# A change to a kernel

A Trainium2 kernel in raw Bass. Each change is traced through the code before it is run; then its result is given, and at the end why.

## The inputs

From the reference program:

~~~python
D_MODEL = 1024
BATCH = 1
SEQ = 256
DEPTH = 1
A_HEADS = 8
A_HEAD_DIM = 64
A_WIDTH = A_HEADS * A_HEAD_DIM
IDX_HEADS = 4
IDX_DIM = 64
TOPK_MAX = 256
B_HEADS = 8
B_NOPE_DIM = 64
B_ROPE_DIM = 32
B_QK_DIM = B_NOPE_DIM + B_ROPE_DIM
B_V_DIM = 64
B_WIDTH = B_HEADS * B_V_DIM
Q_LORA = 256
KV_LORA = 128
ROPE_THETA = 10000.0
REL_BUCKETS = 32
REL_MAX_DIST = 128
N_BRANCHES = 2
D_FF = 4 * D_MODEL
Q_BLOCK = 128
EPS = 1e-6
NEG_INF = -1e30
IN_SIZES = (A_WIDTH, A_HEAD_DIM, A_HEAD_DIM, IDX_HEADS * IDX_DIM, IDX_DIM, IDX_HEADS,
            Q_LORA, KV_LORA, B_ROPE_DIM, N_BRANCHES * D_MODEL)
D_IN = sum(IN_SIZES)
DEPTH_2 = 2
N_MIXERS = 2
N_HEADS = 16
HEAD_DIM = 64
ATTN_WIDTH = N_HEADS * HEAD_DIM
A_KV_HEADS = 2
A_WINDOW = 128
B_KV_HEADS = 2
CMP_BLOCK = 32
CMP_STRIDE = 16
CMP_HIDDEN = 256
SEL_BLOCK = 64
SEL_TOPK = 16
SEL_LOCAL = 2
B_WINDOW = 512
REL_MAX_DIST_2 = 1024
D_FF_2 = -(-(8 * D_MODEL) // (3 * 256)) * 256
BLOCK_Q = 128
SEL_QCHUNK = 64
RMS_EPS = 1e-6
def setup_inputs(seed=0):
    out = dict(first_inputs(seed))
    for name, value in second_inputs(seed + 1).items():
        if name != "x":
            out[name + "_2"] = value
    return out
def setup_inputs(seed=0):
    import zlib
    import numpy as np
    out = dict(_drawn_inputs(seed))
    spreads = {}
    factors = {'b_gate': 8.0,
     'q_latent_norm_g': 8.0,
     'kv_latent_norm_g': 8.0,
     'mlp_norm_g': 3.018,
     'attn_norm_2': 3.616,
     'a_b_qkv_2': 4.778,
     'a_sinks_2': 4.181,
     'b_cmp_pos_2': 4.162}
    for name, (base, spread) in spreads.items():
        noise = np.random.default_rng([zlib.crc32(name.encode()), seed]).standard_normal(out[name].shape)
        drawn = base * np.exp(spread * noise) if base else spread * noise
        out[name] = jnp.asarray(drawn.astype(out[name].dtype))
    for name, factor in factors.items():
        out[name] = (out[name] * factor).astype(out[name].dtype)
    return out
~~~

## The kernel

This version passes the check below. Parts that the changes do not touch are left out, as marked.

~~~python
import math
from contextlib import ExitStack
import numpy as np
import concourse.bass as bass
from concourse import mybir
from concourse.alu_op_type import AluOpType as ALU
F32 = mybir.dt.float32
F32R = mybir.dt.float32r
BF16 = mybir.dt.bfloat16
I32 = mybir.dt.int32
ACT = mybir.ActivationFunctionType
AX = mybir.AxisListType
P = 128
T = 256
NT = T // P
D = 1024
KC = D // P
HD = 64
# ... lines 19 to 29 left out
EPS = 1e-6
# ... lines 31 to 38 left out
COL = {}
_at = 0
for _n, _k in VECS:
    COL[_n] = _at
# ... lines 43 to 81 left out
    slots, tiles, stage = [], [], {}
# ... lines 83 to 87 left out
        stage[name] = (len(slots), len(tiles))
    def plain(w, layer, kc0, kc, c0, cols, cuts=None):
# ... lines 90 to 130 left out
    for layer in range(2):
# ... lines 132 to 152 left out
SLOTS, TILES, STAGE = weight_slots()
def area(work, at, *shape):
    n = int(np.prod(shape))
    ap = work[:, at:at + n]
    names = "abcd"[:len(shape)]
    if len(shape) == 1:
        return ap
    return ap.rearrange(f"p ({' '.join(names)}) -> p {' '.join(names)}",
                        **{k: v for k, v in zip(names[1:], shape[1:])})
def build_program(nc, A, out):
    ctx = ExitStack()
    with ctx:
        def sb(name, shape, dt=F32, where=ctx):
            return where.enter_context(nc.sbuf_tensor(name, shape, dt))
        def sem(name):
            return ctx.enter_context(nc.semaphore(name))
# ... lines 169 to 173 left out
        bigc = area(big, 0, KC, T)
# ... lines 175 to 178 left out
        hh = sb("hh", [P, KC, T], F32R)
        hl = sb("hl", [P, KC, T], F32R)
        ident = sb("ident_sb", [P, P])
        ones = sb("ones", [P, P])
        cols = sb("cols", [P, NVEC + 32])
# ... lines 184 to 186 left out
        var = sb("var", [P, T])
        rstd = sb("rstd", [P, T])
        rtmp = sb("rtmp", [P, T])
# ... lines 190 to 213 left out
        eps = sb("eps_col", [P, 1])
# ... lines 215 to 220 stand in the diff
        s1.close()
# ... lines 222 to 251 left out
        qs = sb("qs", [P, 16, T], F32R, where=s6)
        kh = sb("kh", [P, 2, 2, T], F32R, where=s6)
# ... lines 254 to 279 left out
        vT = area(work, 20352, 4, T)
# ... lines 281 to 294 left out
        c_tmp = area(work, 21888, 3, 4 * 2 * NC)
# ... lines 296 to 301 stand in the diff
        consts = sem("consts_loaded")
# ... lines 303 to 307 left out
        hi_done = sem("tile_hi_done")
# ... lines 309 to 314 stand in the diff
        eps_in = sem("eps_written")
        pool_ready = sem("pool_constants")
        x_done = sem("x_chunk_done")
        x_part = sem("x_chunk_with_first_half")
        q_hi = sem("query_or_key_hi_done")
# ... lines 320 to 325 stand in the diff
        norm_done = sem("normalised")
        hh_done = sem("h_hi_done")
        h_done = sem("h_pair_done")
# ... lines 329 to 331 left out
        ev_act = sem("evacuated_by_act")
# ... lines 333 to 394 left out
        UNITS = []
# ... lines 396 to 414 left out
        for g in range(2):
            for w in range(2):
                for t in range(NT):
                    u = dict(name=("slc", "win")[w], t=t, nk=P * (t + 1), scale=HD ** -0.5, branch=1 + w, g=g,
# ... lines 419 to 421 left out
                             bias=lambda h, t=t, g=g: bias2[:, 8 * g + h, P * (1 - t):T])
                    u["first"] = w == 0
                    UNITS.append(u)
        for g in range(2):
            for t in range(NT):
                UNITS.append(dict(name="cmp", t=t, nk=NC, scale=HD ** -0.5, branch=0, g=g, first=False, y=4 * g,
# ... lines 428 to 430 left out
                                  bias=lambda h, t=t, g=g: biasC[:, t, :, 8 * g + h]))
# ... lines 432 to 449 left out
        def t_out(u, k):
            C, rows = (UNITS[u]["nk"] + P - 1) // P, min(P, UNITS[u]["nk"])
# ... lines 452 to 458 stand in the diff
               "ck", "cv", "xo1", "xo3"]
        ev = {n: (ev_act, i + 1) for i, n in enumerate(EVA)} | {n: (ev_dve, i + 1) for i, n in enumerate(EVD)}
        NORM = {}
        for i, n in enumerate(["attn", "mlp", "mid", "attn2_0", "ffn2_0", "attn2_1", "ffn2_1", "final"]):
            NORM[n] = i
        PAIR = {n: i for i, n in enumerate(n for n in NORM if n != "mid")}
        SUM_OF = {"mlp": "out", "mid": "ff2", "ffn2_0": "wo0", "attn2_1": "down0", "ffn2_1": "wo1", "final": "down1"}
        SUMMED = list(SUM_OF)
        SQ_AT, _n = {}, 0
# ... lines 468 to 481 stand in the diff
            H_AT[name], ND_AT[name] = _n, _m
            _n += 8 if name in LATE else 4
            _m += 0 if name in LATE else 4
        FF_NORM = {"ff1": "mlp", "gu0": "ffn2_0", "gu1": "ffn2_1"}
        NORM_G = {"attn": COL["attn_norm_g"], "mlp": COL["mlp_norm_g"], "attn2_0": COL["attn_norm_2"],
                  "ffn2_0": COL["ffn_norm_2"], "attn2_1": COL["attn_norm_2"] + 8, "ffn2_1": COL["ffn_norm_2"] + 8}
        LAST_HALF = {"out": 0, "wo0": KC, "wo1": KC}
# ... lines 489 to 494 stand in the diff
            return 2 + i % 2
        def x_ready(pe_or, name, fc):
            pe_or.wait_ge(x_done, 8 * RES[name] + fc + 1)
        fills = [0] * 8
        filled = {}
        @block.tensor
        def _(pe):
            released = {}
            def open_bank(b, reader):
                if b in released:
                    pe.wait_ge(*released[b])
                released[b] = reader
            def close_bank(mm, name, b):
                fills[b] += 1
                filled[name] = (full[b], fills[b])
                mm.then_inc(full[b], 1)
# ... lines 511 to 540 left out
            def to_rows(name, i, r0, width, b, ready):
                pe.wait_ge(*ready)
                open_bank(b, ev[name])
                r = slice(r0, r0 + width)
                for t in range(NT):
                    mm = pe.transpose(psum[b][:, width * t:width * t + width], vT[r, i, P * t:P * t + P], ident[r, r])
                close_bank(mm, name, b)
            def tile_ready(n, more=0):
                pe.wait_ge(lo_done, n + 1 + more)
            def half(b, j=0):
                return psum[b][:, T * j:T * j + T]
# ... lines 552 to 565 left out
            def variance(name, chunks, count, wait):
                b = 2
                open_bank(b, (var_done, wait))
                for k in range(count):
                    if k % 2 == 0 or name in ("cq", "ckv"):
                        yield k
# ... lines 572 to 578 stand in the diff
                    pe.wait_ge(sq_sum, SUM_AT[name] + BY_POOL[name] + 1)
                    pe.matmul(half(2), ones[:, :], bigc[:, 0, :], start=True, stop=False)
                    for i, k in enumerate(range(BY_POOL[name], KC)):
                        pe.wait_ge(squares, SQ_AT[name] + i + 1)
# ... lines 583 to 594 left out
            feature_tile(n, half(0), hh, hl, norm="attn").then_inc(tiles_done, 1)
# ... lines 596 to 792 left out
            def stage_loop(name, body):
                tpi, passes, rest, _ = LOOP[name]
                with pe.Fori(0, passes) as i:
                    body(i, ST[name], tpi * i)
                for p in range(rest):
                    body(passes + p, ST[name] + tpi * (passes + p), 0)
# ... lines 799 to 818 left out
            def down_tiles(i, n0, more, name):
# ... lines 820 to 833 left out
            stage_loop("ff1", lambda i, n0, more: up_tiles(i, n0, more, "ff1"))
# ... lines 835 to 847 stand in the diff
                    tile_ready(m)
                    open_bank(b, (x_part, KC * layer + fc + 1))
# ... lines 850 to 861 stand in the diff
                    scores(5)
                    transposes(4, (0, 1))
                    projected(8, 0, "sq6")
# ... lines 865 to 888 left out
                    first_half(6, 2)
# ... lines 890 to 908 stand in the diff
                    transposes(8, (2, 3))
                    scores(10)
                    pe.wait_ge(*ev["vslc"])
# ... lines 912 to 919 left out
                    def compressor(i):
                        kv, j = i // 4, i % 4
# ... lines 922 to 927 left out
                        for k in range(4):
                            jp = 4 * j + k
                            at = slice(2 * NC * jp, 2 * NC * (jp + 1))
# ... lines 931 to 1033 left out
        def _(act):
            ordered = [0]
            next_hi = [0]
            def step(ins):
                ordered[0] += 1
                ins.then_inc(act_seq, 1)
            def settled():
                act.wait_ge(act_seq, ordered[0])
# ... lines 1042 to 1047 left out
            def prefetch(n):
                while next_hi[0] <= min(n, len(TILES) - 1):
                    split_high(next_hi[0])
                    next_hi[0] += 1
            def tile(n):
                prefetch(n + 3)
                act.wait_ge(tiles_done, n + 1)
            def half(b, j=0):
                return psum[b][:, T * j:T * j + T]
# ... lines 1057 to 1077 left out
            def root(i):
                name, width = VARW[i - 1]
                act.wait_ge(*filled[f"var_{name}"])
                act.activation(rstd[:, :], half(2), ACT.Ln, scale=1.0 / width, bias=eps[:, :]).then_inc(ln_done, 1)
                act.wait_ge(ln_done, i)
                act.activation(rstd[:, :], rstd[:, :], ACT.Exp, scale=-0.5).then_inc(rstd_raw, 1)
# ... lines 1084 to 1088 left out
            def norm(name, wait):
                square_x(name, wait)
                root(VARI[name])
                if name not in ("mid", "final"):
                    high(name)
# ... lines 1094 to 1101 left out
            def both_halves(dst, src, bias=None):
                for i in range(2):
                    o = dst(slice(HD * i, HD * i + HD))
                    if bias is None:
                        ins = act.activation(o, src, ACT.Copy)
                    else:
                        ins = act.activation(o, src, ACT.Identity, bias=bias)
                return ins
# ... lines 1110 to 1192 left out
            def exps(u, k):
                U = UNITS[u]
# ... lines 1195 to 1229 left out
            def take_columns(u):
                U = UNITS[u]
# ... lines 1232 to 1282 left out
            def stage_loop(name, body):
                tpi, passes, rest, _ = LOOP[name]
                prefetch(ST[name] + 2)
                looping[0] = True
                with act.Fori(0, passes) as i:
                    body(i, ST[name], 32 * i, tpi * i)
                looping[0] = False
# ... lines 1290 to 1343 stand in the diff
                    take_transposed(5, 2)
# ... lines 1345 to 1368 left out
                    prefetch(ST["wo0"] + 10)
# ... lines 1370 to 1385 stand in the diff
                        ins.then_inc(ev_act, 1)
                    def compressor_high(kv):
                        act.wait_ge(x_pos, kv + 1)
                        act.activation(xch[:, kv, :], xc_raw[:, kv, :], ACT.Copy).then_inc(cx_hi, 1)
                    def compressed_rows(kv):
                        act.wait_ge(tiles_done, ST["cmp"] + 4 * kv + 4)
                        act.activation(craw[0:2 * NC, kv, :], half(0)[0:2 * NC, :], ACT.Copy).then_inc(ev_act, 1)
# ... lines 1393 to 1408 stand in the diff
                                   scale=-1.0).then_inc(g48_e, 1)
# ... lines 1410 to 1425 stand in the diff
                    compressor_rows(n + 13, 0)
# ... lines 1427 to 1516 left out
                name = f"gu{layer}"
# ... lines 1518 to 1524 stand in the diff
                act.activation(y_out[:, b // 2, 0:512], psum[4 + b][:, :], ACT.Copy).then_inc(ev_act, 1)
        @block.vector
        def _(dve):
            ordered = [0]
            next_lo = [0]
            def step(ins):
                ordered[0] += 1
                ins.then_inc(dve_seq, 1)
            def settled():
                dve.wait_ge(dve_seq, ordered[0])
# ... lines 1535 to 1538 left out
            def prefetch(n):
                while next_lo[0] <= min(n, len(TILES) - 1):
                    split_low(next_lo[0])
                    next_lo[0] += 1
            def tile(n):
                prefetch(n + 3)
                dve.wait_ge(tiles_done, n + 1)
            def half(b, j=0):
                return psum[b][:, T * j:T * j + T]
# ... lines 1548 to 1552 left out
            for b in range(4):
                dve.wait_ge(*filled[f"xT{b}"])
                dve.tensor_copy(x[:, 2 * b:2 * b + 2, :], psum[4 + b][:, :].rearrange("p (k t) -> p k t", k=2)).then_inc(x_done, 2)
# ... lines 1556 to 1573 stand in the diff
                    dve.wait_ge(hh_done, H_AT[name] + j + 1)
                    dve.tensor_tensor(hl[:, 2 * j:2 * j + 2, :], bigc[:, 2 * j:2 * j + 2, :],
                                      hh[:, 2 * j:2 * j + 2, :].bitcast(F32), ALU.subtract).then_inc(h_done, 1)
# ... lines 1577 to 1590 left out
            def key_steps(c):
                for t in range(NT):
                    if c:
                        dve.wait_ge(*filled[f"steps{c - 1}{t}"])
                    rows = 64 * (t + 1)
# ... lines 1596 to 1785 left out
                        ins = dve.tensor_tensor_reduce(out=s_buf[u % 2][:, h, 0:nk], in0=s_out(u, k)[:, j, :], in1=U["bias"](h),
                                                       scale=-U["scale"], scalar=-LOW1 if h8 is None else nsinks[:, h8:h8 + 1],
                                                       op0=ALU.add, op1=ALU.min, accum_out=mn[:, u % 3, h:h + 1])
# ... lines 1789 to 1901 left out
            def stage_loop(name, body):
                tpi, passes, rest, _ = LOOP[name]
                prefetch(ST[name] + 2)
                looping[0] = True
                with dve.Fori(0, passes) as i:
                    body(i, ST[name], tpi * i)
                looping[0] = False
                next_lo[0] = ST[name] + tpi * passes + 3
                for p in range(rest):
                    body(passes + p, ST[name] + tpi * (passes + p), 0)
# ... lines 1912 to 1939 left out
            def ff2_tiles(i, n0, more):
                for j in range(8):
                    split_low_ahead(n0 + j, more)
                for f in range(2):
# ... lines 1944 to 1978 stand in the diff
                            ins.then_inc(ev_dve, 1)
                def keys_low(w, src, first_hi, bias=None):
                    for g in range(2):
                        dve.wait_ge(q_hi, first_hi + g)
                        r = slice(HD * g, HD * g + HD)
                        for i in range(2):
                            o = kl[HD * i:HD * i + HD, w, g, :]
                            hi = kh[r, w, g, :].bitcast(F32)
# ... lines 1987 to 1994 left out
# ... lines 1995 to 2017 stand in the diff
                    prefetch(ST["wo0"] + 3)
# ... lines 2019 to 2032 left out
                else:
# ... lines 2034 to 2039 left out
                    def compressor_low(kv):
                        dve.wait_ge(cx_hi, 3 + kv)
                        dve.tensor_tensor(xcl[:, kv, :], xc_raw[:, kv, :], xch[:, kv, :].bitcast(F32), ALU.subtract)\
                           .then_inc(cx_done, 1)
                    def values_in_rows(w, b):
# ... lines 2045 to 2081 stand in the diff
                    prefetch(n + 18)
# ... lines 2083 to 2137 left out
                square_projection(f"wo{layer}", COL["a_b_o_2"] if layer == 0 else None)
                root(f"ffn2_{layer}", D)
                prefetch(ST[f"gu{layer}"] + 2)
# ... lines 2141 to 2147 stand in the diff
                dve.tensor_copy(y_out[:, b // 2, 512 * (b % 2):512 * (b % 2) + 512], psum[4 + b][:, :]).then_inc(ev_dve, 1)
        @block.gpsimd
        def _(pool):
# ... lines 2151 to 2189 left out
            def load_bias(w):
                each = P // COPIES
                for b in range(each):
                    src = bass.AP(tensor=tables.tensor, offset=tables.offset + w * 16 * COPIES * SPAN + 2 * P - b,
# ... lines 2194 to 2203 left out
            def hidden_loop(name):
# ... lines 2205 to 2209 left out
                if name != "ff1":
# ... lines 2211 to 2217 stand in the diff
                    pool.wait_ge(sq_one, k + one_at + 1)
                    pool.tensor_tensor(bigc[:, 0:1, :], bigc[:, 0:1, :], bigc[:, 1:2, :], ALU.add).then_inc(sq_sum, 1)
                    pool.wait_ge(sq_sum, k + SUM_AT[name] + 2)
# ... lines 2221 to 2278 left out
def kernel(**inputs):
# ... lines 2280 to 2283 left out
    for name, value in [*inputs.items(), *(("c_" + k, v) for k, v in CONST.items())]:
        a = np.ascontiguousarray(value)
        arrays[name + "_in"] = a
        A[name] = nc.dram_tensor(name + "_in", a.shape, mybir.dt.from_np(a.dtype), kind="ExternalInput").ap()
# ... lines 2288 to 2291 left out
~~~

## The check

Each version is built for the chip and then run in the instruction-level simulator with its race detector on. The run must end, and the outputs must be finite and agree with the reference within bounds. A version can fail by a data race, a semaphore race, a deadlock, NaN or inf, wrong values, a read of memory that it has not written, or a refusal by the build. The simulator fills memory that was never written with NaN and refuses most reads of bytes that still belong to an earlier tile. The race detector takes semaphore waits and drains, with what follows from them, as order. Queue order serves between TensorE's matmuls and transposes, except in the row-tile case below; on another engine it does not order a compute instruction's write after an earlier compute instruction's read, whatever the distance. It also counts as data races, when nothing orders them, two engines on one PSUM bank and 32-partition quadrant, reads included; two matmuls from different row tiles of one tiling mode into one bank and quadrant; and two Pool instructions in which different Q7 cores both read or both write the same 16 partitions, the cores being counted from each operand's start partition. A wait on an engine's compute instruction covers its earlier compute instructions. Most reads of SBUF or PSUM bytes last written under another tensor's name are refused, padding included.

## Change 1, to the kernel above

~~~diff
--- before.py
+++ after.py
@@ -215,6 +215,7 @@
         iw = sb("iw", [P, NT, 4])
         max8 = sb("max8", [P, 8])
         max8_free = sb("credit_place", [P, 1])
+        gain2 = sb("mid_and_attention_gain", [P, KC])
         W = 22912
         s1 = ExitStack()
         work = sb("work", [P, W], where=s1)
@@ -296,6 +297,8 @@
         y_out = area(work, 0, NT, D)
         xc_raw = area(work, 18304, 2, 16 * 2 * NC)
         rope_tmp = area(work, 16768, 4, MH * MR // 2)
+        scaled_q = [area(work, 10240, 4, T), area(work, 19264, 4, T)]
+        mid_rstd, mid_var, mid_tmp = (area(work, 11264 + T * i, T) for i in range(3))
         psum = [ctx.enter_context(nc.psum_tensor(f"bank{i}", [P, 512], F32)) for i in range(8)]
         tables = nc.dram_tensor("bias_tables", [2, 16, COPIES, SPAN], F32, kind="Internal").ap()
         x_loaded = sem("x_loaded")
@@ -309,6 +312,8 @@
         lo_done = sem("tile_lo_done")
         tiles_done = sem("tiles_done")
         full = [sem(f"bank_full{i}") for i in range(8)]
+        gain_in = sem("mid_and_attention_gain_ready")
+        scaled = sem("projection_times_root")
         act_seq = sem("act_order")
         dve_seq = sem("dve_order")
         pool_seq = sem("pool_order")
@@ -320,6 +325,7 @@
         squares = sem("squares_done")
         sq_one = sem("chunk_squared")
         sq_sum = sem("squares_summed")
+        mid_step = sem("chunk_times_gain_and_its_square")
         ln_done = sem("variance_log_done")
         var_done = sem("variance_done")
         rstd_raw = sem("rstd_started")
@@ -452,7 +458,7 @@
             return psum[T_BANK + k % 2][0:rows, 0:2 * C * P].rearrange("p (j c q) -> p j c q", j=2, c=C)
         EVA = (["ak", "iq0", "tables0", "tables1", "biasC", "iq1", "ik", "cq0", "cq1", "ckv", "krT", "aq0", "aq1", "aq2", "aq3",
                 "uq00", "uq01", "uq10", "uq11", "qT0", "qT1", "qT2", "qT3"]
-               + ["svT", "vslcT", "g48T", "vwinT", "kcmp", "vcmp", "craw0", "craw1", "chid", "xo0", "xo2"])
+               + ["kcmp", "vcmp", "craw0", "craw1", "chid", "xo0", "xo2"])
         EVD = ["cols", "oh_up", "av", "iw", "kr", "ukv00", "ukv01", "ukv10", "ukv11", "kT0", "kT1", "kT2", "kT3",
                "sq0", "sq1", "sq2", "sq3", "sk", "sq4", "sv", "sq5", "sq6", "sq7",
                "nq0", "nq1", "nq2", "nq3", "kslc", "kwin", "vslc", "nq4", "vwin", "g48", "nq5", "nq6", "nq7",
@@ -468,14 +474,14 @@
         BY_POOL = {name: 4 if name in ("ffn2_0", "ffn2_1") else 7 for name in SUMMED}
         for name in NORM:
             SQ_AT[name] = _n
-            _n += KC - BY_POOL[name] if name in SUMMED else 4
+            _n += {"mid": 2, "attn2_0": 0}.get(name, KC - BY_POOL[name] if name in SUMMED else 4)
         SUM_AT, _n = {}, 0
         for name in SUMMED:
             SUM_AT[name] = _n
-            _n += BY_POOL[name] + 1
+            _n += (BY_POOL[name] + 1) * (2 if name == "mid" else 1)
         VARW = [(n, {"cq": 256, "ckv": 128}.get(n, D)) for n in
                 ["attn", "cq", "ckv", "mlp", "mid", "attn2_0", "ffn2_0", "attn2_1", "ffn2_1", "final"]]
-        LATE = {"mlp": "out", "ffn2_0": "wo0", "ffn2_1": "wo1"}
+        LATE = {"mlp": "out", "attn2_0": "ff2", "ffn2_0": "wo0", "attn2_1": "down0", "ffn2_1": "wo1"}
         LATE_OF = {v: k for k, v in LATE.items()}
         H_AT, ND_AT, _n, _m = {}, {}, 0, 0
         for name in PAIR:
@@ -489,6 +495,13 @@
         RES = {"out": 1, "ff2": 2, "mid": 3, "wo0": 4, "down0": 5, "wo1": 6, "down1": 7}
         CHUNK0 = {"ff1": 0, "gu0": FF1 // P, "gu1": FF1 // P + FF2 // P}
         GLU0 = {"gu0": 3, "gu1": 3 + 3 * (FF2 // P)}
+        GAIN = {"attn2_0": gain2[:, :], "attn2_1": cols[:, NORM_G["attn2_1"]:NORM_G["attn2_1"] + KC]}
+        SCALED = ["sq0", "sq1", "sq2", "sq3", "sk", "sv", "sq4", "sq5", "sq6", "sq7",
+                  "nq0", "nq1", "nq2", "nq3", "kslc", "vslcT", "g48T", "kwin", "vwinT",
+                  "nq4", "nq5", "nq6", "nq7", "kcmp", "vcmp"]
+        sc = {name: (scaled, i + 1) for i, name in enumerate(SCALED)}
+        def scaled_at(name):
+            return scaled_q[SCALED.index(name) >= 10][:, SCALED.index(name) % 4, :]
         LOOP = {"ff1": (8, 3, 1, 1024), "ff2": (8, 3, 1, 256), "gu0": (8, 5, 0, 512), "gu1": (8, 5, 0, 512),
                 "down0": (4, 3, 1, 256), "down1": (4, 3, 1, 256)}
         def norm_var_bank(i):
@@ -572,7 +585,15 @@
                     mm = pe.matmul(half(b), ones[:, :], chunks[:, k, :], start=(k == 0), stop=(k == count - 1))
                 close_bank(mm, f"var_{name}", b)
             VAR = ["attn", "cq", "ckv", "mlp", "mid", "attn2_0", "ffn2_0", "attn2_1", "ffn2_1", "final"]
-            BUSY = {"attn": 12, "mlp": 0, "mid": 12, "attn2_0": 16, "ffn2_0": 0, "attn2_1": 20, "ffn2_1": 0, "final": 16}
+            BUSY = {"attn": 12, "mlp": 0, "ffn2_0": 0, "attn2_1": 0, "ffn2_1": 0, "final": 16}
+            def two_sums():
+                open_bank(2, (var_done, VAR.index("attn2_0") + 1))
+                for i, (acc, last) in enumerate(((0, 7), (2, 6))):
+                    pe.wait_ge(squares, SQ_AT["mid"] + i + 1)
+                    pe.matmul(half(2, i), ones[:, :], bigc[:, last, :], start=True, stop=False)
+                    pe.wait_ge(sq_sum, SUM_AT["mid"] + 2 * BY_POOL["mid"] + 1 + i)
+                    mm = pe.matmul(half(2, i), ones[:, :], bigc[:, acc, :], start=False, stop=True)
+                close_bank(mm, "var_mid", 2)
             def main_variance(name):
                 if name in SUMMED:
                     open_bank(2, (var_done, VAR.index(name) + 1))
@@ -835,13 +856,11 @@
             stage_loop("ff2", ff2_tiles)
             for b in range(2):
                 released[b] = (x_done, 8 * RES["ff2"] + 7 + b)
-            main_variance("mid")
             for layer in range(2):
-                main_variance(f"attn2_{layer}")
                 n = ST["qkv"] if layer == 0 else ST["nsa"]
                 def projected(j, b, name):
                     tile_ready(n + j)
-                    open_bank(b, ev[name])
+                    open_bank(b, sc[name])
                     feature_tile(n + j, half(b)[0:TILES[n + j][4], :], hh, hl, norm=f"attn2_{layer}" if j == 0 else None).then_inc(tiles_done, 1)
                 def first_half(fc, b):
                     m = ST[f"wo{layer}"] + fc
@@ -850,12 +869,14 @@
                     feature_tile(m, half(b), yh, yl, ready=(lambda k: (y_done, 6 + 4 * layer)) if fc == 0 else None)\
                         .then_inc(tiles_done, 1)
                 if layer == 0:
-                    for j in range(4):
-                        projected(j, j % 2, f"sq{j}")
+                    projected(0, 0, "sq0")
+                    two_sums()
+                    for j in range(1, 4):
+                        projected(j, (1, 3, 4)[j - 1], f"sq{j}")
                     projected(4, 0, "sk")
-                    projected(5, 1, "svT")
+                    projected(5, 1, "sv")
                     projected(6, 0, "sq4")
-                    to_rows("sv", 0, 0, P, 1, ev["svT"])
+                    to_rows("sv", 0, 0, P, 1, sc["sv"])
                     pe.wait_ge(*ev["sk"])
                     scores(4)
                     projected(7, 0, "sq5")
@@ -890,19 +911,21 @@
                     rows_to_columns(7)
                     first_half(7, 3)
                 else:
-                    for j in range(4):
-                        projected(j, j % 2, f"nq{j}")
+                    projected(0, 0, "nq0")
+                    main_variance("attn2_1")
+                    for j in range(1, 4):
+                        projected(j, (1, 3, 4)[j - 1], f"nq{j}")
                     projected(4, 6, "kslc")
                     projected(5, 7, "vslcT")
                     projected(6, 0, "g48T")
                     projected(7, 1, "kwin")
                     projected(8, 0, "vwinT")
-                    to_rows("vslc", 0, 0, P, 6, ev["vslcT"])
+                    to_rows("vslc", 0, 0, P, 6, sc["vslcT"])
                     pe.wait_ge(*ev["kslc"])
                     scores(8)
                     projected(9, 0, "nq4")
-                    to_rows("g48", 2, 0, 48, 1, ev["g48T"])
-                    to_rows("vwin", 1, 0, P, 6, ev["vwinT"])
+                    to_rows("g48", 2, 0, 48, 1, sc["g48T"])
+                    to_rows("vwin", 1, 0, P, 6, sc["vwinT"])
                     scores(9)
                     transposes(8, (0, 1))
                     projected(10, 0, "nq5")
@@ -1290,54 +1313,78 @@
                 next_hi[0] = ST[name] + tpi * passes + 3
                 for p in range(rest):
                     body(passes + p, ST[name] + tpi * (passes + p), 0, 0)
-            def only_splits(tpi):
+            def splits(stage):
+                late = {s: n for n, s in LATE.items() if n in GAIN}.get(stage)
                 def body(i, n0, turn, more):
-                    for j in range(tpi):
+                    for j in range(LOOP[stage][0]):
                         split_high_ahead(n0 + j, turn, more)
+                    if late is None:
+                        return
+                    for f in range(2):
+                        fc = bass.ds(2 * i + f, 1)
+                        act.wait_ge(x_done, 8 * RES[stage] + 2 * i + f + 1)
+                        act.activation(hh[:, fc, :], x[:, fc, :], ACT.Copy, scale=GAIN[late][:, fc]).then_inc(hh_done, 1)
                 return body
             stage_loop("ff1", lambda i, n0, turn, more: up_tiles(i, n0, turn, more, "ff1"))
-            stage_loop("ff2", only_splits(8))
-            norm("mid", 8 * RES["ff2"])
+            act.wait_ge(gain_in, 1)
+            act.preload_act_table_set("natural_log_exp_and_others")
+            stage_loop("ff2", splits("ff2"))
             for layer in range(2):
-                norm(f"attn2_{layer}", 8 * RES[("mid", "down0")[layer]])
                 n = ST[("qkv", "nsa")[layer]]
-                def query_high(m, j, b):
-                    tile(m)
+                if layer == 0:
+                    g = COL["final_norm_g"] + 7
+                    act.activation(bigc[:, 7, :], x[:, 7, :], ACT.Square).then_inc(squares, 1)
+                    act.activation(bigc[:, 6, :], x[:, 7, :], ACT.Square, scale=cols[:, g:g + 1]).then_inc(squares, 1)
+                    prefetch(n + 3)
+                    i = VARI["mid"]
+                    for at, (r, v) in enumerate(((rstd[:, :], var[:, :]), (mid_rstd, mid_var))):
+                        act.wait_ge(var_done, i + at)
+                        act.activation(r, v, ACT.Ln).then_inc(ln_done, 1)
+                        act.wait_ge(ln_done, i + at)
+                        act.activation(r, r, ACT.Exp, scale=-0.5).then_inc(rstd_raw, 1)
+                else:
+                    act.activation(bigc[:, 7, :], x[:, 7, :], ACT.Square).then_inc(squares, 1)
+                    prefetch(n + 3)
+                    root(VARI["attn2_1"])
+                def query_high(m, j):
+                    name = f"{'sn'[layer]}q{j}"
+                    prefetch(m + 4)
+                    act.wait_ge(*sc[name])
                     for e in range(2):
                         r = slice(HD * e, HD * e + HD)
                         if layer == 0:
                             bias = cols[r, COL["a_b_qkv_2"] + j:COL["a_b_qkv_2"] + j + 1]
-                            act.activation(qs[r, 2 * j + e, :], half(b)[r, :], ACT.Identity, bias=bias).then_inc(q_hi, 1)
+                            act.activation(qs[r, 2 * j + e, :], scaled_at(name)[r, :], ACT.Identity, bias=bias).then_inc(q_hi, 1)
                         else:
-                            act.activation(qs[r, 2 * j + e, :], half(b)[r, :], ACT.Copy).then_inc(q_hi, 1)
+                            act.activation(qs[r, 2 * j + e, :], scaled_at(name)[r, :], ACT.Copy).then_inc(q_hi, 1)
                 if layer == 0:
                     for j in range(4):
-                        query_high(n + j, j, j % 2)
-                    tile(n + 4)
+                        query_high(n + j, j)
+                    prefetch(n + 7)
+                    act.wait_ge(*sc["sk"])
                     for g in range(2):
                         r = slice(HD * g, HD * g + HD)
-                        both_halves(lambda o: kh[o, 0, g, :], psum[0][r, 0:T],
+                        both_halves(lambda o: kh[o, 0, g, :], scaled_at("sk")[r, :],
                                     cols[r, COL["a_b_qkv_2"] + 8:COL["a_b_qkv_2"] + 9]).then_inc(q_hi, 1)
-                    tile(n + 5)
-                    act.activation(vT[:, 0, :], psum[1][:, 0:T], ACT.Copy).then_inc(ev_act, 1)
-                    query_high(n + 6, 4, 0)
+                    prefetch(n + 8)
+                    query_high(n + 6, 4)
                     exps(4, 0)
                     exps(4, 1)
-                    query_high(n + 7, 5, 0)
+                    query_high(n + 7, 5)
                     exps(4, 2)
                     exps(4, 3)
                     sink_exp(4)
                     take_transposed(4, 0)
                     take_transposed(4, 1)
                     exps(5, 0)
-                    query_high(n + 8, 6, 0)
+                    query_high(n + 8, 6)
                     take_transposed(4, 2)
                     take_transposed(4, 3)
                     exps(5, 1)
                     exps(5, 2)
                     exps(5, 3)
                     sink_exp(5)
-                    query_high(n + 9, 7, 0)
+                    query_high(n + 9, 7)
                     take_transposed(5, 0)
                     take_transposed(5, 1)
                     exps(6, 0)
@@ -1370,16 +1417,20 @@
                     take_columns(7)
                 else:
                     for j in range(4):
-                        query_high(n + j, j, j % 2)
-                    def keys_high(m, w, b):
-                        tile(m)
+                        query_high(n + j, j)
+                    def keys_high(m, w):
+                        name = ("kslc", "kwin")[w]
+                        prefetch(m + 3)
+                        act.wait_ge(*sc[name])
                         for g in range(2):
-                            both_halves(lambda o: kh[o, w, g, :], psum[b][HD * g:HD * g + HD, 0:T]).then_inc(q_hi, 1)
+                            both_halves(lambda o: kh[o, w, g, :], scaled_at(name)[HD * g:HD * g + HD, :]).then_inc(q_hi, 1)
                     def compressor_rows(m, kv):
-                        tile(m)
+                        name = ("kcmp", "vcmp")[kv]
+                        prefetch(m + 3)
+                        act.wait_ge(*sc[name])
                         for g in range(2):
                             for a in range(2):
-                                src = psum[0][HD * g:HD * g + HD, a:a + 1]
+                                src = scaled_at(name)[HD * g:HD * g + HD, a:a + 1]
                                 src = bass.AP(tensor=src.tensor, offset=src.offset, ap=[src.ap[0], [2, 16], [16, NC]])
                                 dst = xc_raw[HD * a:HD * a + HD, kv, :].rearrange("p (j g c) -> p j g c", j=16, g=2)
                                 ins = act.activation(dst[:, :, g, :], src, ACT.Copy)
@@ -1393,16 +1444,12 @@
                     def exps_behind(u, *groups):
                         for k in groups:
                             exps(u, k)
-                    keys_high(n + 4, 0, 6)
-                    tile(n + 5)
-                    act.activation(vT[:, 0, :], psum[7][:, 0:T], ACT.Copy).then_inc(ev_act, 1)
-                    tile(n + 6)
-                    act.activation(vT[0:48, 2, :], psum[0][0:48, 0:T], ACT.Copy).then_inc(ev_act, 1)
-                    keys_high(n + 7, 1, 1)
-                    tile(n + 8)
-                    act.activation(vT[:, 1, :], psum[0][:, 0:T], ACT.Copy).then_inc(ev_act, 1)
+                    keys_high(n + 4, 0)
+                    prefetch(n + 9)
+                    keys_high(n + 7, 1)
+                    prefetch(n + 11)
                     exps_behind(8, 0, 1)
-                    query_high(n + 9, 4, 0)
+                    query_high(n + 9, 4)
                     exps_behind(8, 2, 3)
                     act.wait_ge(*filled["g48"])
                     act.activation(gate48[:, :, :], psum[1][:, 0:96].rearrange("p (t n) -> p t n", t=NT), ACT.Exp,
@@ -1410,16 +1457,16 @@
                     take_transposed(8, 0)
                     take_transposed(8, 1)
                     exps_behind(9, 0)
-                    query_high(n + 10, 5, 0)
+                    query_high(n + 10, 5)
                     take_transposed(8, 2)
                     take_transposed(8, 3)
                     exps_behind(9, 1, 2)
-                    query_high(n + 11, 6, 0)
+                    query_high(n + 11, 6)
                     exps_behind(9, 3)
                     take_transposed(9, 0)
                     take_transposed(9, 1)
                     exps_behind(10, 0)
-                    query_high(n + 12, 7, 0)
+                    query_high(n + 12, 7)
                     take_transposed(9, 2)
                     take_transposed(9, 3)
                     exps_behind(10, 1, 2, 3)
@@ -1518,7 +1565,9 @@
                 act.preload_act_table_set("sigmoid_and_others")
                 stage_loop(name, lambda i, n0, turn, more: up_tiles(i, n0, turn, more, name))
                 up_tiles(5, ST[name] + 40, 0, 0, name, 4)
-                stage_loop(f"down{layer}", only_splits(4))
+                if layer == 0:
+                    act.preload_act_table_set("natural_log_exp_and_others")
+                stage_loop(f"down{layer}", splits(f"down{layer}"))
             norm("final", 8 * RES["down1"])
             for b in (0, 2):
                 act.wait_ge(*filled[f"xo{b}"])
@@ -1556,18 +1605,20 @@
             dve.wait_ge(*filled["cols"])
             dve.tensor_copy(cols[:, :], psum[0][:, 0:NVEC + 32]).then_inc(ev_dve, 1)
             dve.wait_ge(*ev["cols"])
+            dve.tensor_tensor(gain2[:, :], cols[:, COL["final_norm_g"]:COL["final_norm_g"] + KC],
+                              cols[:, NORM_G["attn2_0"]:NORM_G["attn2_0"] + KC], ALU.mult).then_inc(gain_in, 1)
             VARN = {n: i + 1 for i, n in enumerate(["attn", "cq", "ckv", "mlp", "mid", "attn2_0", "ffn2_0", "attn2_1", "ffn2_1", "final"])}
             def root(name, width):
                 dve.wait_ge(ln_done, VARN[name])
                 dve.tensor_scalar(var[:, :], half(2), 1.0 / width, EPS, ALU.mult, ALU.add).then_inc(var_done, 1)
                 dve.wait_ge(rstd_raw, VARN[name])
-                step(dve.tensor_tensor(rtmp[:, :], rstd[:, :], rstd[:, :], ALU.mult))
+                refine(rstd[:, :], var[:, :], rtmp[:, :])
+            def refine(r, v, t):
+                step(dve.tensor_tensor(t, r, r, ALU.mult))
                 settled()
-                step(dve.scalar_tensor_tensor(out=rtmp[:, :], in0=rtmp[:, :], scalar=-0.5, in1=var[:, :],
-                                              op0=ALU.mult, op1=ALU.mult))
+                step(dve.scalar_tensor_tensor(out=t, in0=t, scalar=-0.5, in1=v, op0=ALU.mult, op1=ALU.mult))
                 settled()
-                step(dve.scalar_tensor_tensor(out=rstd[:, :], in0=rtmp[:, :], scalar=1.5, in1=rstd[:, :],
-                                              op0=ALU.add, op1=ALU.mult))
+                step(dve.scalar_tensor_tensor(out=r, in0=t, scalar=1.5, in1=r, op0=ALU.add, op1=ALU.mult))
                 settled()
             def norm(name, g0=None):
                 def low(j):
@@ -1944,35 +1995,59 @@
                     dve.wait_ge(tiles_done, n0 + 7 + f + more)
                     xf = x[:, bass.ds(2 * i + f, 1), :]
                     dve.tensor_tensor(xf, half(f).unsqueeze(1), xf, ALU.add).then_inc(x_done, 1)
-            def down_tiles(i, n0, more):
+                    low_of_sum("attn2_0", 2 * i + f)
+            def low_of_sum(name, fc):
+                at = bass.ds(fc, 1)
+                dve.wait_ge(hh_done, H_AT[name] + fc + 1)
+                dve.wait_ge(x_done, 8 * RES[LATE[name]] + fc + 1)
+                dve.scalar_tensor_tensor(out=hl[:, at, :], in0=x[:, at, :], scalar=GAIN[name][:, at],
+                                         in1=hh[:, at, :].bitcast(F32), op0=ALU.mult, op1=ALU.subtract).then_inc(h_done, 1)
+            def down_tiles(i, n0, more, layer):
                 for f in range(2):
                     split_low_ahead(n0 + 2 * f, more)
                     split_low_ahead(n0 + 2 * f + 1, more)
                     dve.wait_ge(tiles_done, n0 + 2 * f + 2 + more)
                     xf = x[:, bass.ds(2 * i + f, 1), :]
                     dve.tensor_tensor(xf, half(f).unsqueeze(1), xf, ALU.add).then_inc(x_done, 1)
+                    if layer == 0:
+                        low_of_sum("attn2_1", 2 * i + f)
             stage_loop("ff1", lambda i, n0, more: up_tiles(i, n0, more, "ff1"))
             stage_loop("ff2", ff2_tiles)
-            root("mid", D)
-            for k in range(KC):
-                dve.scalar_tensor_tensor(out=x[:, k, :], in0=x[:, k, :],
-                                         scalar=cols[:, COL["final_norm_g"] + k:COL["final_norm_g"] + k + 1],
-                                         in1=rstd[:, :], op0=ALU.mult, op1=ALU.mult).then_inc(x_done, 1)
             for layer in range(2):
-                norm(f"attn2_{layer}")
                 n = ST[("qkv", "nsa")[layer]]
-                def query_low(m, j, bank, his):
-                    tile(m)
+                prefetch(n + 3)
+                if layer == 0:
+                    i = VARN["mid"]
+                    dve.wait_ge(*filled["var_mid"])
+                    step(dve.tensor_scalar(rtmp[:, :], half(2), EPS / D, EPS * EPS, ALU.mult, ALU.add))
+                    settled()
+                    dve.scalar_tensor_tensor(out=var[:, :], in0=half(2, 1), scalar=1.0 / D, in1=rtmp[:, :],
+                                             op0=ALU.mult, op1=ALU.add).then_inc(var_done, 1)
+                    dve.tensor_scalar(mid_var, half(2), 1.0 / D, EPS, ALU.mult, ALU.add).then_inc(var_done, 1)
+                    prefetch(n + 4)
+                    dve.wait_ge(rstd_raw, i)
+                    refine(rstd[:, :], var[:, :], rtmp[:, :])
+                else:
+                    root("attn2_1", D)
+                def scale(name, m, bank, to=None):
+                    rows = TILES[m][4]
+                    prefetch(m + 3)
+                    dve.wait_ge(tiles_done, m + 1)
+                    dst = scaled_at(name) if to is None else vT[0:rows, to, :]
+                    dve.tensor_tensor(dst, half(bank)[0:rows, :], rstd[0:rows, :], ALU.mult).then_inc(scaled, 1)
+                def query_low(j, his):
+                    src = scaled_at(f"{'sn'[layer]}q{j}")
+                    dve.wait_ge(*sc[f"{'sn'[layer]}q{j}"])
                     for e in range(2):
                         a, b = slice(HD * e, HD * e + HD), slice(HD * (1 - e), HD * (1 - e) + HD)
                         dve.wait_ge(q_hi, his + e + 1)
                         hi = qs[a, 2 * j + e, :].bitcast(F32)
                         if layer == 0:
                             bias = cols[a, COL["a_b_qkv_2"] + j:COL["a_b_qkv_2"] + j + 1]
-                            ins = dve.scalar_tensor_tensor(out=qs[b, 2 * j + e, :], in0=half(bank)[a, :], scalar=bias,
+                            ins = dve.scalar_tensor_tensor(out=qs[b, 2 * j + e, :], in0=src[a, :], scalar=bias,
                                                            in1=hi, op0=ALU.add, op1=ALU.subtract)
                         else:
-                            ins = dve.tensor_tensor(qs[b, 2 * j + e, :], half(bank)[a, :], hi, ALU.subtract)
+                            ins = dve.tensor_tensor(qs[b, 2 * j + e, :], src[a, :], hi, ALU.subtract)
                         if e == 0:
                             step(ins)
                         else:
@@ -1995,23 +2070,47 @@
                 def add_half(fc, b):
                     prefetch(ST[f"wo{layer}"] + fc + 4)
                     dve.wait_ge(tiles_done, ST[f"wo{layer}"] + fc + 1)
-                    dve.tensor_tensor(x[:, fc, :], half(b), x[:, fc, :], ALU.add).then_inc(x_part, 1)
+                    if layer == 0:
+                        g = COL["final_norm_g"] + fc
+                        dve.wait_ge(x_done, 8 * RES["mid"] + 8)
+                        dve.scalar_tensor_tensor(out=x[:, fc, :], in0=x[:, fc, :], scalar=cols[:, g:g + 1], in1=half(b),
+                                                 op0=ALU.mult, op1=ALU.add).then_inc(x_part, 1)
+                    else:
+                        dve.tensor_tensor(x[:, fc, :], half(b), x[:, fc, :], ALU.add).then_inc(x_part, 1)
                 if layer == 0:
-                    for j in range(4):
-                        query_low(n + j, j, j % 2, 2 * j)
-                    tile(n + 4)
-                    keys_low(0, psum[0], 9, cols[:, COL["a_b_qkv_2"] + 8:COL["a_b_qkv_2"] + 9])
-                    query_low(n + 6, 4, 0, 10)
+                    def residual_times_root(a):
+                        o = x[:, 4 * a:4 * a + 4, :]
+                        dve.tensor_tensor(o, o, mid_rstd.unsqueeze(1).broadcast_to([P, 4, T]), ALU.mult).then_inc(x_done, 4)
+                    scale("sq0", n, 0)
+                    scale("sq1", n + 1, 1)
+                    query_low(0, 0)
+                    scale("sq2", n + 2, 3)
+                    query_low(1, 2)
+                    scale("sq3", n + 3, 4)
+                    query_low(2, 4)
+                    scale("sk", n + 4, 0)
+                    query_low(3, 6)
+                    scale("sv", n + 5, 1, 0)
+                    keys_low(0, scaled_at("sk"), 9, cols[:, COL["a_b_qkv_2"] + 8:COL["a_b_qkv_2"] + 9])
+                    dve.wait_ge(rstd_raw, VARN["mid"] + 1)
+                    refine(mid_rstd, mid_var, mid_tmp)
+                    scale("sq4", n + 6, 0)
                     dve.wait_ge(*filled["sv"])
                     dve.tensor_tensor(v2[:, 0, :, :], psum[1][:, 0:T].rearrange("p (t d) -> p t d", t=NT),
                                       bv_row[:, :].unsqueeze(1).broadcast_to([P, NT, P]), ALU.add).then_inc(ev_dve, 1)
+                    query_low(4, 10)
                     dve.wait_ge(bias2_in, 16 * P // COPIES)
                     soften(4)
-                    query_low(n + 7, 5, 0, 12)
+                    scale("sq5", n + 7, 0)
                     soften(5)
-                    query_low(n + 8, 6, 0, 14)
+                    query_low(5, 12)
+                    scale("sq6", n + 8, 0)
+                    residual_times_root(0)
+                    query_low(6, 14)
                     finish(4)
-                    query_low(n + 9, 7, 0, 16)
+                    scale("sq7", n + 9, 0)
+                    residual_times_root(1)
+                    query_low(7, 16)
                     soften(6)
                     y_low(4)
                     finish(5)
@@ -2045,37 +2144,50 @@
                         name = ("vslc", "vwin")[w]
                         dve.wait_ge(*filled[name])
                         dve.tensor_copy(v2[:, w, :, :], psum[b][:, 0:T].rearrange("p (t d) -> p t d", t=NT)).then_inc(ev_dve, 1)
-                    for j in range(4):
-                        query_low(n + j, j, j % 2, 18 + 2 * j)
-                    tile(n + 4)
-                    keys_low(0, psum[6], 18 + 9)
-                    tile(n + 7)
-                    keys_low(1, psum[1], 18 + 11)
+                    scale("nq0", n, 0)
+                    scale("nq1", n + 1, 1)
+                    query_low(0, 18)
+                    scale("nq2", n + 2, 3)
+                    query_low(1, 20)
+                    scale("nq3", n + 3, 4)
+                    query_low(2, 22)
+                    scale("kslc", n + 4, 6)
+                    query_low(3, 24)
+                    scale("vslcT", n + 5, 7, 0)
+                    keys_low(0, scaled_at("kslc"), 18 + 9)
+                    scale("g48T", n + 6, 0, 2)
+                    scale("kwin", n + 7, 1)
                     prefetch(n + 11)
+                    scale("vwinT", n + 8, 0, 1)
+                    keys_low(1, scaled_at("kwin"), 18 + 11)
                     values_in_rows(0, 6)
                     dve.wait_ge(bias2_in, 32 * P // COPIES)
                     soften(8)
-                    query_low(n + 9, 4, 0, 18 + 12)
+                    scale("nq4", n + 9, 0)
                     values_in_rows(1, 6)
+                    query_low(4, 18 + 12)
                     soften(9)
                     dve.wait_ge(g48_e, 1)
                     step(dve.tensor_scalar(gate48[:, :, :], gate48[:, :, :], 1.0, None, ALU.add))
                     settled()
                     dve.reciprocal(gate48[:, :, :], gate48[:, :, :]).then_inc(ev_dve, 1)
                     dve.wait_ge(*ev["g48"])
-                    query_low(n + 10, 5, 0, 18 + 14)
+                    scale("nq5", n + 10, 0)
                     soften(10)
+                    query_low(5, 18 + 14)
                     finish(8)
-                    query_low(n + 11, 6, 0, 18 + 16)
-                    query_low(n + 12, 7, 0, 18 + 18)
+                    scale("nq6", n + 11, 0)
+                    scale("nq7", n + 12, 0)
+                    query_low(6, 18 + 16)
                     soften(11)
+                    query_low(7, 18 + 18)
                     finish(9)
-                    prefetch(n + 16)
+                    scale("kcmp", n + 13, 0)
                     soften(12)
                     compressor_positions(0)
                     finish(10)
                     compressor_low(0)
-                    prefetch(n + 17)
+                    scale("vcmp", n + 14, 0)
                     soften(13)
                     compressor_positions(1)
                     finish(11)
@@ -2141,7 +2253,7 @@
                 name = f"gu{layer}"
                 stage_loop(name, lambda i, n0, more: up_tiles(i, n0, more, name))
                 up_tiles(5, ST[name] + 40, 0, name, 4)
-                stage_loop(f"down{layer}", down_tiles)
+                stage_loop(f"down{layer}", lambda i, n0, more: down_tiles(i, n0, more, layer))
             norm("final", COL["final_norm_2"])
             for b in (1, 3):
                 dve.wait_ge(*filled[f"xo{b}"])
@@ -2211,7 +2323,29 @@
                     hidden_low(passes, name, 2)
             def sum_squares(name):
                 m, stage, count = SUMMED.index(name), SUM_OF[name], BY_POOL[name]
-                base, one_at = 8 * RES[stage], SUM_AT[name] - m
+                base, one_at = 8 * RES[stage], sum(BY_POOL[before] for before in SUMMED[:m])
+                def two_sums(k):
+                    g = COL["final_norm_g"] + k
+                    at = SUM_AT[name] + 2 * (k + 1)
+                    pool.wait_ge(x_done, k + base + 1)
+                    pool.tensor_tensor(bigc[:, 1:2, :], x[:, k:k + 1, :], x[:, k:k + 1, :], ALU.mult).then_inc(sq_one, 1)
+                    pool.tensor_scalar(bigc[:, 3, :], x[:, k, :], cols[:, g:g + 1], None, ALU.mult).then_inc(mid_step, 1)
+                    pool.wait_ge(sq_one, k + one_at + 1)
+                    pool.tensor_tensor(bigc[:, 0:1, :], bigc[:, 0:1, :], bigc[:, 1:2, :], ALU.add).then_inc(sq_sum, 1)
+                    pool.wait_ge(mid_step, 2 * k + 1)
+                    pool.tensor_tensor(bigc[:, 4, :], bigc[:, 3, :], bigc[:, 3, :], ALU.mult).then_inc(mid_step, 1)
+                    pool.wait_ge(mid_step, 2 * k + 2)
+                    pool.wait_ge(sq_sum, at + 1)
+                    pool.tensor_tensor(bigc[:, 2, :], bigc[:, 2, :], bigc[:, 4, :], ALU.add).then_inc(sq_sum, 1)
+                    pool.wait_ge(sq_sum, at + 2)
+                if name == "mid":
+                    pool.wait_ge(x_done, base + 1)
+                    pool.memset(bigc[:, 0, :], 0.0).then_inc(sq_sum, 1)
+                    pool.memset(bigc[:, 2, :], 0.0).then_inc(sq_sum, 1)
+                    pool.wait_ge(sq_sum, SUM_AT[name] + 2)
+                    for k in range(count):
+                        two_sums(k)
+                    return
                 def chunk(k, index):
                     pool.wait_ge(x_done, k + base + 1)
                     pool.tensor_tensor(bigc[:, 1:2, :], x[:, index, :], x[:, index, :], ALU.mult).then_inc(sq_one, 1)
~~~

### Trace

1. Hunks in order.
- `gain2` [P, KC], SBUF. `scaled_q`: two 4-slot areas of `work`, at 10240 and 19264. `mid_rstd`, `mid_var`, `mid_tmp` at 11264, 11520 and 11776.
- Semaphores `gain_in`, `scaled`, `mid_step`.
- EVA loses `svT`, `vslcT`, `g48T`, `vwinT`. EVD is unchanged.
- SQ_AT, SUM_AT and LATE: `mid` doubles its sums, and `attn2_0` and `attn2_1` become LATE.
- GAIN, SCALED (25 names), `scaled_at` = index mod 4.
- PE: `two_sums` in bank 2; the first four projections of each layer in banks 0, 1, 3, 4; banks released by `sc`.
- ACT: `hh` written inside the ff2 and down0 loops; two roots in layer 0; queries and keys read `scaled_q`.
- DVE: `hl` from `low_of_sum`; `scale` multiplies PSUM by `rstd`; `query_low` and `keys_low` read `scaled_q`; residual scaled by `mid_rstd`.
- Pool: `two_sums` in `bigc` 0 to 4.

2. Is the algebra right? With M1 = mean(x²) and M2 = mean((gx)²), the joint root is 1/sqrt(M2 + EPS·(M1 + EPS)). The code forms `half(2)*EPS/D + EPS*EPS` and adds `half(2,1)/D`. They agree. Biases are added after the scaling. Closed.

3. Do the sums count out? Pool: two memsets give SUM_AT+2. Chunk k uses `at = SUM_AT + 2*(k+1)`; k=0 reaches 3 and 4, k=3 reaches 9 and 10, k=6 reaches 15 and 16. PE waits for `2*7+1+i`, which is 15 then 16, and SUM_AT advances by 16. Slots 1, 3 and 4 are rewritten only after `wait_ge(sq_sum, at + 2)`, which covers their readers. Offset `one_at` is the sum of the earlier BY_POOL counts, equal to the old `SUM_AT - m`.

4. Does the second `start=True` in bank 2 spoil the first group? Group 0 is finished before group 1 starts. The Trainium skill (PSUM) says first_mm clears bits and not data, so half 0 keeps its sum. Closed.

5. Do the root counters agree? VARI["mid"] is 5. DVE increments `var_done` to 5 (`var`) and 6 (`mid_var`). ACT waits for 5, then 6, and raises `ln_done` and `rstd_raw` to 5 and 6. Bank 2 is released at `VAR.index("attn2_0") + 1` = 6. `attn2_1` has its one root afterwards at 8. Closed.

6. Can the ff2 or down0 loop lock? ACT splits its pass's tiles, then waits for `x_done` at 8*RES+2i+f+1. In down0, DVE raises `x_done` for the chunk before `low_of_sum` waits for `hh_done`, and ACT's wait needs only tiles whose splits were issued. First pass i=0 gives chunks 0 and 1, the last i=3 gives 6 and 7. `hh_done` counts 8, as H_AT gives LATE names. `hh` is overwritten only after a tile of the later stage, so PE's reads of it in ff1 or gu0 are over. No cycle is seen. The pointer scalar `GAIN[...][:, at]` is [P, 1] SBUF, legal on both engines.

7. Does EVD still match DVE's order? The list has `sk, sq4, sv`; DVE now increments `sk`, `sv`, `sq4`. So `ev["sq4"]` is met by the copy of `sv`, before `query_low(4, 10)`. PE issues `projected(8, 0, "sq6")` behind `sc["sq5"]`, a DVE instruction after `query_low(4)`, so later second-group scores are covered. `ev["sv"]` only comes later, and `query_low(4)` needs only tile n+6. Layer 1 swaps `nq4` and `vwin` likewise; `sc["nq5"]` covers `nq4`. Closed for the printed uses.

8. Do the slots of layer 0 get reused safely? sk (4) takes slot 0 from sq0. `query_low(2)` waits for `sc["sq2"]`, whose instruction follows `query_low(0)` on DVE, so the old read is covered; ACT's read is covered by `q_hi`. sq4, sq5 and sq6 come after `refine(mid_rstd, ...)`, whose `settled()` covers `query_low(2)`, `query_low(3)` and `keys_low`. Slot 1 goes from sq1 to sq7 after the same `settled()`, which covers `query_low(1)` too. Closed.

9. Same question in layer 1. Indices: nq0 10, nq1 11, nq2 12, nq3 13, kslc 14, kwin 17, nq4 19, nq5 20, nq6 21, nq7 22, kcmp 23, vcmp 24. Slots are 2, 3, 0, 1, 2, 1, 3, 0, 1, 2, 3, 0. kslc over nq0: `query_low(2)` waits for `sc["nq2"]`, after `query_low(0)`; covered. kwin over nq3: both slot 1. DVE runs `scale("kslc", n + 4, 6)`, `query_low(3, 24)`, `scale("vslcT", ...)`, `keys_low(0, ...)`, `scale("g48T", ...)`, `scale("kwin", n + 7, 1)`. `query_low(3)` reads `src[a, :]` of slot 1; kwin writes all of slot 1.

10. Which wait between them covers that read? By the check, DVE queue order does not order a write after an earlier read.
- `tiles_done` n+8 for kwin: PE's tile n+7 needs `lo_done` n+8, made by `prefetch(m + 3)` inside kslc's scale, before `query_low(3)`. Its bank 1 waits for `sc["nq1"]`. Neither covers.
- `tiles_done` n+6 and n+7: earlier still.
- `q_hi` 27 and 28 in `keys_low`: ACT's `keys_high` waited for `sc["kslc"]`, issued before `query_low(3)`.
- Low splits n+8 to n+10 wait for ACT's high splits; ACT has waited for nothing later than `sc["kslc"]` there, as far as printed. Ring waits on earlier tiles would reach low splits older still.
- `ev["nq3"]` is the natural completion mark; PE's printed waits before tile n+7 do not use it, and scores(8) follows projected(8).
- DVE's `sc` wait in `query_low(3)` itself precedes its reads.
The middle of `keys_low` and the split bodies are left out; a `settled()` there would close this, and none is printed.

11. Remaining slots. nq4 over nq1: `query_low(3)` waits for `sc["nq3"]`, after `query_low(1)`. nq5, nq6 and nq7 follow the `settled()` of `gate48`. kcmp over nq4: the same `settled()` follows `query_low(4)`. vcmp over nq5: `query_low(7)` waits for `sc["nq7"]`, after `query_low(5)`. All close.

12. Residual: `residual_times_root` adds 4 and 4 to `x_done`, and `add_half` waits for 8*3+8 = 32. Pool's and ACT's reads of `x` are behind `filled["var_mid"]`. Closed. Other uses of `work` at 10240 and 19264 are left out; `xc_raw` ends at 18304+960 = 19264, and `vT` starts at 20352, so the second area fits.

13. Weighing: sums, counters, banks and loops close. The one open access is DVE's write of kwin into slot 1 after its own unsettled reads of nq3 in `query_low(3)`; it stands on every schedule unless a left-out line waits. The forecast is a data race in `work` in layer 1.

Verdict before the run: it fails with a data race (chance of passing: 30 in 100).

### Result

The version failed with a data race.

~~~text
RaceCondition: Single-core race (core 0)
WRITE(work) without proper synchronization with prior op READ(work) which is DVE instruction #848, but this WRITE is only synchronized with DVE instructions through #847.
Prior Instruction I-10187 : DVE TensorTensor wait:S[query_or_key_hi_done]>=25 out=[dt.float32r@qs_set+263680:[[4096, 64], [1, 256]]] in=[dt.float32@work_set+19520:[[22912, 64], [1, 256]], dt.float32@qs_set+1536:[[4096, 64], [1, 256]]] op=AluOpType.subtract  update:S[dve_order]++1
Current Instruction I-10207 : DVE TensorTensor wait:S[tiles_done]>=206 out=[dt.float32@work_set+19520:[[22912, 128], [1, 256]]] in=[dt.float32@bank1_set:[[512, 128], [1, 256]], dt.float32@rstd_set:[[256, 128], [1, 256]]] op=AluOpType.mult  update:S[projection_times_root]++1
~~~

## Trying a fix

Steps 9 and 10 found this fault. READ I-10187 at work+19520 (19264+256, slot 1), waiting for query_or_key_hi_done 25, is `query_low(3, 24)` at e=0; WRITE I-10207 is `scale("kwin", n + 7, 1)`. A repair can supply a wait covering both reads.

~~~diff
--- before.py
+++ after.py
@@ -2157,4 +2157,5 @@
                     keys_low(0, scaled_at("kslc"), 18 + 9)
                     scale("g48T", n + 6, 0, 2)
+                    dve.wait_ge(*ev["kslc"])
                     scale("kwin", n + 7, 1)
                     prefetch(n + 11)
~~~

`ev["kslc"]` is raised by `keys_low(0, ...)`, behind both halves of `query_low(3, 24)`, so the wait covers #848 and its partner before slot 1 is rewritten. No count or space changes. The key instructions already issued need only `q_hi` 27 and 28, so no cycle appears. The other slot reuses recount as covered. The exact increment in `keys_low` is likely, not printed, and later parts of layer 1 could still hide a fault. Chance of passing: 77 in 100.

The patched version passed the check.

The run confirms that a wait on `ev["kslc"]` orders the rewrite of slot 1; the patched version was not run on a chip. The patch cures the fault with a real completion wait. It waits for more than the fault needs, namely the end of `keys_low(0, ...)`, where `ev["nq3"]` names the needed reads exactly. That `keys_low` raises the mark was inferred from left-out lines. The order of names in `EVD` could also be mended.

## Why change 1 failed

The deciding rule is the check's: on an engine other than TensorE, queue order does not order a compute instruction's write after an earlier compute instruction's read, whatever the distance. Before the change the queries were read straight from PSUM, and `open_bank(b, ev[name])` held the refill of a bank until DVE's last reader had completed.

On a chip, harm is unlikely: the Trainium skill calls VectorE strict FIFO, and several DVE instructions lie between. Not run.

The trace in hindsight. Steps 9 and 10 decided it, and both hold: slot 1 is shared by nq3 and kwin, and no printed wait covers `query_low(3)`. The message settles step 10's open doubt: neither the left-out middle of `keys_low` nor the split bodies held a wait that covers the read, since order reaches only one instruction short of it. Step 7's shifted marks (`sq4` with `sv`, `nq4` with `vwin`) stay in the patched version, which passed, so the old order of names did not fail the check. The slots closed in steps 8 and 11 got no wait of their own, and the run reported no race on them. Step 6 rested partly on left-out split bodies, step 7 on left-out uses of the marks.

To carry over. When a change moves operands from PSUM banks into rotating SBUF slots, list for each slot the last reader on each engine before each rewrite, and find a wait that covers that reader's completion, even when the reader and the writer share an engine.
